# A change to a kernel

A Trainium2 kernel in Tile for eight cores. Each change is traced through the code before it is run; then its result is given, and at the end why.

## The inputs

From the reference program:

~~~python
D_MODEL = 2048
BATCH = 1
SEQ = 512
DEPTH = 1
CHUNK = 64
MIX_WIDTH = D_MODEL
SSM_WIDTH = MIX_WIDTH // 2
POOL_WIDTH = MIX_WIDTH - SSM_WIDTH
SSM_GROUP = 16
SSM_GROUPS = SSM_WIDTH // SSM_GROUP
SSM_STATE = 64
POOL_WINDOWS = (2, 4, 8, 16)
POOL_GROUPS = len(POOL_WINDOWS)
POOL_GROUP = POOL_WIDTH // POOL_GROUPS
D_FF = ((8 * D_MODEL // 3 + 255) // 256) * 256
EPS = 1e-6
DT_MIN = 1e-3
DT_MAX = 1e-1
kernel_name = "hybrid_s5_multiscale_pool_block"
_drawn_inputs = setup_float32
def setup_float32(seed: int = 0) -> dict:
    key = jax.random.key(0)
    ks = jax.random.split(key, 24)
    f32 = jnp.float32
    nrm = lambda k, shape, s: jax.random.normal(k, shape, f32) * s
    gain = lambda k, shape: 1.0 + 0.02 * jax.random.normal(k, shape, f32)
    G, P, H = SSM_GROUPS, SSM_STATE, SSM_GROUP
    lam_im0 = jnp.pi * jnp.arange(P, dtype=f32)
    return {
        "x": jax.random.normal(ks[0], (BATCH, SEQ, D_MODEL), f32),
        "norm_mix": gain(ks[1], (DEPTH, D_MODEL)),
        "w_in": nrm(ks[2], (DEPTH, D_MODEL, MIX_WIDTH), D_MODEL ** -0.5),
        "lambda_re": -0.5 + 0.01 * jax.random.normal(ks[3], (DEPTH, G, P), f32),
        "lambda_im": lam_im0 + 0.01 * jax.random.normal(ks[4], (DEPTH, G, P), f32),
        "log_step": jax.random.uniform(ks[5], (DEPTH, G), f32, math.log(DT_MIN), math.log(DT_MAX)),
        "b_re": nrm(ks[6], (DEPTH, G, P, H), (2.0 * H) ** -0.5),
        "b_im": nrm(ks[7], (DEPTH, G, P, H), (2.0 * H) ** -0.5),
        "c_re": nrm(ks[8], (DEPTH, G, H, P), (2.0 * P) ** -0.5),
        "c_im": nrm(ks[9], (DEPTH, G, H, P), (2.0 * P) ** -0.5),
        "d_skip": nrm(ks[10], (DEPTH, G, H), 1.0),
        "w_glu": nrm(ks[11], (DEPTH, SSM_WIDTH, SSM_WIDTH), SSM_WIDTH ** -0.5),
        "b_glu": nrm(ks[12], (DEPTH, SSM_WIDTH), 0.01),
        "w_pool": nrm(ks[13], (DEPTH, POOL_GROUPS, POOL_GROUP, POOL_GROUP), POOL_GROUP ** -0.5),
        "b_pool": nrm(ks[14], (DEPTH, POOL_GROUPS, POOL_GROUP), 0.01),
        "pool_scale": gain(ks[15], (DEPTH, POOL_WIDTH)),
        "w_out": nrm(ks[16], (DEPTH, MIX_WIDTH, D_MODEL), MIX_WIDTH ** -0.5),
        "norm_ffn": gain(ks[17], (DEPTH, D_MODEL)),
        "w_gate": nrm(ks[18], (DEPTH, D_MODEL, D_FF), D_MODEL ** -0.5),
        "w_up": nrm(ks[19], (DEPTH, D_MODEL, D_FF), D_MODEL ** -0.5),
        "w_down": nrm(ks[20], (DEPTH, D_FF, D_MODEL), D_FF ** -0.5),
        "norm_final": gain(ks[21], (D_MODEL,)),
    }
def setup_float32(seed=0):
    import zlib
    import numpy as np
    out = dict(_drawn_inputs(seed))
    spreads = {}
    factors = {'norm_mix': 4.434,
     'lambda_re': 64.0,
     'lambda_im': 31.0,
     'log_step': 31.904,
     'b_re': 43.608,
     'b_im': 44.04,
     'c_re': 43.84,
     'c_im': 43.552,
     'b_glu': 186.409,
     'b_pool': 8.0,
     'pool_scale': 5.025,
     'norm_ffn': 12.511,
     'norm_final': 21.157}
    for name, (base, spread) in spreads.items():
        noise = np.random.default_rng([zlib.crc32(name.encode()), seed]).standard_normal(out[name].shape)
        drawn = base * np.exp(spread * noise) if base else spread * noise
        out[name] = __import__('jax').numpy.asarray(drawn.astype(out[name].dtype))
    for name, factor in factors.items():
        out[name] = (out[name] * factor).astype(out[name].dtype)
    return out
def setup_inputs():
    return {k: jnp.asarray(v).astype(jnp.bfloat16) for k, v in setup_float32(0).items()}
~~~

## The kernel

This version passes the check below.

~~~python
from contextlib import ExitStack
import ml_dtypes
import numpy as np
import concourse.bass as bass
from concourse import mybir
from concourse.libnrt import PhysicalAddress, logical_to_physical_core_id
from concourse.replica_groups import get_dma_mask_from_physical
F32 = mybir.dt.float32
BF = mybir.dt.bfloat16
ALU = mybir.AluOpType
ACT = mybir.ActivationFunctionType
AX = ("core_a", "core_b", "hbm")
NCH = 64
T = 8
L = 512
D = 2048
DFF = 704
EPS = 1e-6
TWO_PI = 6.283185307179586
C1 = 6.28125
C2 = float(np.float32(0.0019350051879882812))
C3 = TWO_PI - C1 - C2
MAGIC = 12582912.0
def input_shard_spec():
    g = (None, AX)
    return {
        "x": (None, AX, None),
        "w_out": (None, None, AX),
        "w_glu": (None, None, AX),
        "b_glu": g,
        "lambda_re": g + (None,),
        "lambda_im": g + (None,),
        "log_step": g,
        "b_re": g + (None, None),
        "b_im": g + (None, None),
        "c_re": g + (None, None),
        "c_im": g + (None, None),
        "d_skip": g + (None,),
        "norm_ffn": g,
        "w_gate": (None, None, AX),
        "w_up": (None, None, AX),
        "w_down": (None, AX, None),
    }
def _consts():
    p = np.arange(128)
    f = {}
    f["ident"] = np.eye(128)
    f["halves"] = p[:, None] % 64 == p[None, :] % 64
    f["tok"] = p[:, None] % 64 == np.arange(64)[None, :]
    gp = p // 64
    f["gp"] = np.stack([gp == 0, gp == 1, -1.0 * (gp == 0), -1.0 * (gp == 1)], 1)
    cg = (p // 16) % 2
    f["cg"] = np.stack([cg == 0, cg == 1], 1)
    f["mult"] = np.tile(np.concatenate([np.arange(8), 8.0 * np.arange(NCH), np.arange(9)]), (128, 1))
    f["sel"] = np.concatenate([(p[:, None] % 16 + 16 * h) == np.arange(32)[None, :] for h in range(2)], 1)
    f["bd"] = p[:, None] // 16 == p[None, :] // 16
    f["jsum"] = p[:, None] % 16 == p[None, :] % 16
    f["jsum3"] = p[:, None] // 8 == p[None, :] // 8
    f["g16"] = p[:, None] == p[None, :] // 16
    f["g8"] = p[:, None] == p[None, :] % 8
    f["sel3"] = np.concatenate([p[:, None] % 16 * 8 + b == p[None, :] for b in range(8)], 1)
    off, cols, n = {}, [], 0
    for k, v in f.items():
        off[k] = (n, n + v.shape[1])
        n += v.shape[1]
        cols.append(v.astype(np.float32))
    fc = np.concatenate(cols, 1).astype(ml_dtypes.bfloat16)
    band = np.zeros((8, 128, 176), ml_dtypes.bfloat16)
    for r in range(8):
        w = (2, 4, 8, 16)[r // 2]
        d = np.arange(144)[None, :] - p[:, None]
        full = np.where((d >= 0) & (d < w), 1.0 / w, 0.0) - (d == 0)
        band[r, :, 0:144] = full
        cnt = np.minimum(np.arange(1, 17), w)[None, :]
        first = np.where((d[:, :16] >= 0) & (d[:, :16] < w), 1.0 / cnt, 0.0) - (d[:, :16] == 0)
        hi = first.astype(ml_dtypes.bfloat16)
        band[r, :, 144:160] = hi
        band[r, :, 160:176] = first - hi.astype(np.float64)
    late = off["jsum"][0]
    return fc, off, late, band.reshape(1024, 176)
def kernel(tc, ins, outs):
    nc = tc.nc
    mul, add, sub = ALU.mult, ALU.add, ALU.subtract
    fc_np, off, late, band_np = _consts()
    fc_d = nc.inline_tensor(fc_np, name="c_bf")
    band_d = nc.inline_tensor(band_np, name="c_band")
    V, G, S, P, TE = nc.vector, nc.gpsimd, nc.sync, nc.scalar, nc.tensor
    pools = {}
    def open_pool(name, kind="sbuf", **kw):
        es = ExitStack()
        p = es.enter_context((tc.sbuf_pool if kind == "sbuf" else tc.psum_pool)(name=name, bufs=1, **kw))
        pools[name] = p
        return p, es
    KEEP = set("sq wg wu w5 hT00 hT01 hT10 hT11 ho st_own st ff rff xr gfin gfin3 gf8 jsf3 hop3 fc vA vB ones mhalf ones_bf sts rt drt jsf".split())
    PA = set("xo xT_own0 xT_own1 xT0 xT1 xg0 xg1 w_in Zr0 Zi0 junk zm01 zm02 zm03 zm04 zm11 zm12 zm13 zm14 cnr cni bnr bni c20 c21 em chp chr chw smp smr smw vec vecb nmx".split())
    PB = set("wd part0 part1 part2 part3 recv0 recv1 recv2 recv3 yo0 yo1 yo2 yo3 fin0 fin1 fin2 fin3".split())
    PC = set("pl_own pl0 pl1 g_own gT0 gT1 y_own0 y_own1 yT0 yT1 t1 t2 zin z t3 t4 h320 h321 hg0 hg1 hb sg0 sg1".split())
    def t(name, shape, dt=F32, **kw):
        pool = "sb" if name in KEEP else "pa" if name in PA else "pb" if name in PB else "pc" if name in PC else "mid" if "ps2" not in pools else "pb"
        return pools[pool].tile(shape, dt, name=name, **kw)
    sb, es_sb = open_pool("sb")
    mid, es_mid = open_pool("mid")
    pa, es_pa = open_pool("pa")
    manual = ExitStack()
    manual.enter_context(tc.manual_schedule(engines={mybir.EngineType.SP, mybir.EngineType.PE, mybir.EngineType.DVE, mybir.EngineType.Activation, mybir.EngineType.Pool}))
    ones = t("ones", [128, 128])
    V.memset(ones[:], 1.0)
    mhalf = t("mhalf", [128, 4])
    V.memset(mhalf[:], -0.5)
    ones_bf = t("ones_bf", [128, 1], BF)
    V.memset(ones_bf[:], 1.0)
    xo = t("xo", [128, 1024], BF)
    for h, q in ((0, S), (1, P)):
        q.dma_start(out=xo[64 * h:64 * h + 64, :], in_=ins["x"][0, :, 1024 * h:1024 * h + 1024])
    fc = t("fc", [128, fc_np.shape[1]], BF)
    G.dma_start(out=fc[:, 0:407], in_=fc_d[:, 0:407])
    nmx = t("nmx", [16, 128], BF)
    P.dma_start(out=nmx[:], in_=ins["norm_mix"][0].rearrange("(k p) -> k p", p=128))
    vec = t("vec", [12, 128], BF)
    ls = t("ls", [4, 2], BF)
    P.dma_start(out=ls[:], in_=ins["log_step"][0].rearrange("(q g) -> q g", g=2))
    G.dma_start(out=vec[4:8, :], in_=ins["lambda_re"][0].rearrange("(q g) p -> q (g p)", g=2))
    G.dma_start(out=vec[8:12, :], in_=ins["lambda_im"][0].rearrange("(q g) p -> q (g p)", g=2))
    warm = t("warm", [128, 1])
    P.activation(warm[:], ones[:, 0:1], ACT.Exp)
    vecb = t("vecb", [20, 128], BF)
    G.dma_start(out=vecb[0:8, :], in_=ins["b_pool"][0].rearrange("k (e p) -> (k e) p", p=128))
    G.dma_start(out=vecb[8:16, :], in_=ins["pool_scale"][0].rearrange("(k p) -> k p", p=128))
    G.dma_start(out=vecb[16:18, :], in_=ins["norm_ffn"][0].rearrange("(k p) -> k p", p=128))
    G.dma_start(out=vecb[18:19, :], in_=ins["b_glu"][:, :])
    G.dma_start(out=vecb[19:20, :], in_=ins["d_skip"][0].rearrange("g h -> (g h)").unsqueeze(0))
    pid = S.partition_id()
    w_in = t("w_in", [128, 16, 2, 128], BF)
    wsrc = ins["w_in"][0].rearrange("(k p) n -> p k n", p=128)
    S.dma_start(out=w_in[:, :, 0, :], in_=wsrc[:, :, bass.ds(pid * 128, 128)])
    cf = {k: fc[:, a:b] for k, (a, b) in off.items()}
    ident, sel = cf["ident"], cf["sel"]
    cn = [t("cnr", [128, 64], BF), t("cni", [128, 64], BF)]
    bn = [t("bnr", [128, 4, 16], BF), t("bni", [128, 4, 16], BF)]
    for i, nm in enumerate(("re", "im")):
        S.dma_start(out=bn[i][:], in_=ins["b_" + nm][0].rearrange("(q g) p h -> (g p) q h", g=2))
    for i, nm in enumerate(("re", "im")):
        S.dma_start(out=cn[i][:], in_=ins["c_" + nm][0].rearrange("g h p -> (g h) p"))
    wp = t("wp", [128, 8, 256], BF)
    S.dma_start(out=wp[:], in_=ins["w_pool"][0].rearrange("k (e p) d -> p (k e) d", p=128))
    S.dma_start(out=fc[:, 407:late], in_=fc_d[:, 407:late])
    wv_load = S.dma_start(out=w_in[:, :, 1, :], in_=wsrc[:, :, bass.ds(pid * 128 + 1024, 128)])
    band = t("band", [128, 176], BF)
    S.dma_start(out=band[:], in_=band_d[bass.ds(pid * 128, 128), :])
    w_out = t("w_out", [128, 16, 256], BF)
    S.dma_start(out=w_out[:, 8:16], in_=ins["w_out"][0, 1024:2048].rearrange("(k p) n -> p k n", p=128))
    w_glu = t("w_glu", [128, 8, 128], BF)
    S.dma_start(out=w_glu[:], in_=ins["w_glu"][0].rearrange("(k p) n -> p k n", p=128))
    S.dma_start(out=w_out[:, 0:8], in_=ins["w_out"][0, 0:1024].rearrange("(k p) n -> p k n", p=128))
    wg = t("wg", [128, 16, DFF], BF)
    wu = t("wu", [128, 16, DFF], BF)
    w5 = t("w5", [128, 16, 128], BF)
    chain, depth = [], [4]
    def wload(out, in_):
        d = S.dma_start(out=out, in_=in_)
        if len(chain) >= depth[0]:
            tc.add_manual_dep(d.ins, chain[-depth[0]].ins.name, mybir.DependencyInfo(mybir.DependencyClass.Sync, mybir.DependencyReason.DATA), reason="pace")
        chain.append(d)
        return d
    def wsub(nm):
        return ins[nm][0].rearrange("(R e p) n -> p R e n", p=128, e=2)
    def pieces(c0, c1):
        return [(w[:].rearrange("p (R e) n -> p R e n", e=2)[:, R:R + 2, e, c0:c1], wsub(nm)[:, R:R + 2, e, c0:c1]) for e in range(2) for R in range(0, 8, 2) for w, nm in ((wg, "w_gate"), (wu, "w_up"))]
    block = pieces(0, 384)
    for p_ in block[:7]:
        wload(*p_)
    xT_own = [t(f"xT_own{i}", [128, 512], BF) for i in range(2)]
    xT = [t(f"xT{i}", [128, 8, 512], BF) for i in range(2)]
    xr = t("xr", [128, 8, 2, 64], BF)
    hT = [[t(f"hT{i}{k}", [128, 8, 256], BF) for k in range(2)] for i in range(2)]
    ho = t("ho", [128, 8, 8, 16], BF)
    st_own, st = t("st_own", [128, 4]), t("st", [128, 8, 4])
    state = {}
    def collective(shared, n):
        es = ExitStack()
        state["cc"] = es.enter_context(tc.collective(replica_groups=[list(range(8))], shared_outs=[x[:] for x in shared], sems=n))
        state["sems"] = list(state["cc"].sems)
        return es
    def send(dst, src, **kw):
        cc, sem = state["cc"], state["sems"].pop(0)
        inc = cc.remote_dma_broadcast_einops(dst, src, remote_sem=sem, **kw)
        cc.wait_inc(sem, inc, acquire=[dst])
    AGP = "R p f -> S p R f"
    ps, es_ps = open_pool("ps1", "psum")
    cc1 = collective([xT[0], xT[1], xr], 3)
    def r(shape, dt=F32, name="r"):
        return ps.tile(shape, dt, name=name, tag="r", bufs=2)
    def h2(shape, dt=F32, name="h2"):
        return ps.tile(shape, dt, name=name, tag="h2", bufs=2)
    gpf = t("gpf", [128, 6])
    V.tensor_copy(gpf[:, 0:4], cf["gp"])
    V.tensor_copy(gpf[:, 4:6], cf["cg"])
    rho = t("rho", [128, 2, 4, NCH])
    G.memset(rho[:, :, :, 0:1], 0.0)
    junk = t("junk", [128, 1024], BF)
    ssx = t("ssx", [128, 2])
    P.activation(junk[:, 0:512], xo[:, 0:512], ACT.Square, scale=float(D) ** -0.5, accum_out=ssx[:, 0:1])
    halves = t("halves", [128, 128])
    V.tensor_copy(halves[:], cf["halves"])
    V.scalar_tensor_tensor(junk[:, 512:1024], xo[:, 512:1024], 1.0 / D, xo[:, 512:1024], mul, mul, accum_out=ssx[:, 1:2])
    gps = h2([128, 16], BF)
    TE.transpose(gps[:], nmx[:], ident[0:16, 0:16])
    tps = []
    def flip(i):
        tp = r([128, 4, 128], BF)
        for kk in range(4):
            TE.transpose(tp[:, kk, :], xo[:, 512 * i + 128 * kk:512 * i + 128 * kk + 128], ident)
        tps.append(tp[:].rearrange("p k (h t) -> p k h t", h=2))
    flip(0)
    pss = h2([128, 512])
    TE.matmul(pss[:, 0:2], halves[:], ssx[:], start=True, stop=True)
    flip(1)
    gm = t("gm", [128, 16])
    V.tensor_copy(gm[:], gps[:])
    V.tensor_copy(vec[0:4, :].rearrange("q (g p) -> q g p", g=2), ls[:].unsqueeze(2).to_broadcast([4, 2, 64]))
    ms = t("ms", [128, 1])
    pss1 = t("pss1", [128, 1])
    V.tensor_copy(pss1[:], pss[:, 1:2])
    V.scalar_tensor_tensor(ms[:], pss[:, 0:1], EPS, pss1[:], add, add)
    r64 = t("r64", [128, 1])
    G.tensor_tensor(r64[:], ms[:], mhalf[:, 0:1], ALU.pow)
    xraw = t("xraw", [128, 16, 64], BF)
    xg = [t(f"xg{i}", [128, 4, 2, 64]) for i in range(2)]
    gmv = gm[:].rearrange("p (h i k) -> p i k h", h=2, i=2)
    def gained(i):
        V.tensor_tensor(xg[i][:], tps[i], gmv[:, i].unsqueeze(3).to_broadcast([128, 4, 2, 64]), mul)
        P.copy(xraw[:].rearrange("p (h i k) t -> p i k h t", h=2, i=2)[:, i], tps[i])
    gained(0)
    vps = h2([128, 12], BF)
    TE.transpose(vps[:], vec[:], ident[0:12, 0:12])
    dr = t("dr", [128, 64])
    V.tensor_scalar(dr[:], cf["tok"], r64[:], 0.5, mul, mul)
    vA = t("vA", [128, 12])
    V.tensor_copy(vA[:], vps[:])
    lam_r, lam_i = vA[:, 4:8], vA[:, 8:12]
    step = t("step", [128, 4])
    P.activation(step[:], vA[:, 0:4], ACT.Exp)
    lq, l2, inv = t("lq", [128, 4]), t("l2", [128, 4]), t("inv", [128, 4])
    are, th = t("are", [128, 4]), t("th", [128, 4])
    a0, _ = off["mult"]
    em = t("em", [128, 4, 9])
    n0, fr = t("n0", [128, 4]), t("fr", [128, 4])
    def chain1():
        V.tensor_tensor(lq[:], lam_r, lam_r, mul)
        V.tensor_tensor(l2[:], lam_i, lam_i, mul)
        V.tensor_tensor(th[:], lam_i, step[:], mul)
        V.tensor_tensor(are[:], lam_r, step[:], mul)
        V.tensor_scalar(n0[:], th[:], 1.0 / TWO_PI, MAGIC, mul, add)
        V.tensor_tensor(em[:], are[:].unsqueeze(2).to_broadcast([128, 4, 9]), fc[:, a0 + 72:a0 + 81].unsqueeze(1).to_broadcast([128, 4, 9]), mul)
        P.activation(em[:], em[:], ACT.Exp)
    def chain2():
        V.tensor_scalar(n0[:], n0[:], -MAGIC, None, add)
        V.tensor_tensor(lq[:], lq[:], l2[:], add)
        V.scalar_tensor_tensor(fr[:], n0[:], -C1, th[:], mul, add)
        V.reciprocal(inv[:], lq[:])
        V.scalar_tensor_tensor(fr[:], n0[:], -C2, fr[:], mul, add)
    def trig_args(nm, n, mcol, meanwhile=None):
        fl, rn, w = (t(nm + x, [128, 2, 4, n]) for x in "prw")
        V.scalar_tensor_tensor(fl[:, 0], fr[:].unsqueeze(2).to_broadcast([128, 4, n]), 1.0 / TWO_PI, fc[:, mcol:mcol + n].unsqueeze(1).to_broadcast([128, 4, n]), mul, mul)
        if meanwhile:
            meanwhile()
        V.tensor_scalar(fl[:, 1], fl[:, 0], 0.25, None, add)
        V.tensor_scalar(rn[:], fl[:], MAGIC, -MAGIC, add, add)
        V.tensor_tensor(w[:], fl[:], rn[:], sub)
        return w
    def trig_vals(nm, n, w):
        o = t(nm + "o", [128, 2, 4, n])
        P.activation(o[:], w[:], ACT.Sin, scale=6.283185)
        return o
    chain1()
    prx = h2([128, 512])
    TE.matmul(prx[:, 0:64], ones[:], dr[:], start=True, stop=True)
    wsc = ps.tile([128, 4, 512], F32, name="wsc", tag="psB")
    def warm_up(n):
        for _ in range(n):
            TE.matmul(wsc[:, 0], ident, xo[:, 0:512], start=True, stop=True)
    warm_up(6)
    vbp = h2([128, 20], BF)
    TE.transpose(vbp[:], vecb[:], ident[0:20, 0:20])
    warm_up(5)
    rbc = prx[:, 0:64].unsqueeze(1).to_broadcast([128, 8, 64])
    def scaled(i):
        xs = V.tensor_tensor(xT_own[i][:].rearrange("p (k t) -> p k t", t=64), xg[i][:].rearrange("p k h t -> p (k h) t"), rbc, mul)
        send(xT[i][:], xT_own[i][:], repeat=AGP)
        return xs
    scaled(0)
    chain2()
    sm = trig_args("sm", 8, a0, lambda: V.tensor_tensor(xg[1][:], tps[1], gmv[:, 1].unsqueeze(3).to_broadcast([128, 4, 2, 64]), mul))
    scs = trig_vals("sm", 8, sm)
    P.copy(xraw[:].rearrange("p (h i k) t -> p i k h t", h=2, i=2)[:, 1], tps[1])
    vB = t("vB", [128, 20])
    P.copy(vB[:], vbp[:])
    bpool, pscale, gffn, bglu, dsk = vB[:, 0:8], vB[:, 8:16], vB[:, 16:18], vB[:, 18:19], vB[:, 19:20]
    xs = scaled(1)
    send(xr[:], xraw[:].rearrange("d (S m) t -> d S m t", m=2), rearrange="R d S m t -> S d R m t")
    tc.add_manual_dep(wv_load.ins, xs.ins.name, mybir.DependencyInfo(mybir.DependencyClass.Sync, mybir.DependencyReason.DATA), reason="pace")
    pr, pi = t("pr", [128, 4, 8]), t("pi", [128, 4, 8])
    V.tensor_tensor(pr[:], em[:, :, 0:8], scs[:, 1], mul)
    V.tensor_tensor(pi[:], em[:, :, 0:8], scs[:, 0], mul)
    M = [t("Mr", [128, 4, 2]), t("Mi", [128, 4, 2])]
    nr = t("nr", [128, 4])
    qa = [t(f"qa{i}", [128, 4]) for i in range(4)]
    V.tensor_scalar(nr[:], pr[:, :, 1], -1.0, None, add)
    V.tensor_tensor(qa[1][:], pi[:, :, 1], lam_i, mul)
    V.tensor_tensor(qa[2][:], pi[:, :, 1], lam_r, mul)
    V.tensor_tensor(qa[0][:], nr[:], lam_r, mul)
    V.tensor_tensor(qa[3][:], nr[:], lam_i, mul)
    V.tensor_tensor(qa[0][:], qa[0][:], qa[1][:], add)
    V.tensor_tensor(qa[2][:], qa[2][:], qa[3][:], sub)
    V.tensor_tensor(M[0][:, :, 0], qa[0][:], inv[:], mul)
    V.tensor_tensor(M[1][:, :, 0], qa[2][:], inv[:], mul)
    Yc, CT = [t("Yr", [128, 4, 16]), t("Yi", [128, 4, 16])], []
    G.tensor_copy(M[0][:, :, 1], pr[:, :, 1])
    G.tensor_copy(M[1][:, :, 1], pi[:, :, 1])
    ZM = [[t(f"ZM{i}{k}", [128, 8, 4, 2, 16], BF) for k in range(2)] for i in range(2)]
    def cmul(E1, E2, out_r, out_i, ar, ai, br, bi, shape, nm):
        p1, p2, p3, p4 = (t(nm + x, shape) for x in "1234")
        if E1 is E2:
            E1.tensor_tensor(p1[:], ar, br, mul)
            E1.tensor_tensor(p2[:], ai, bi, mul)
            E1.tensor_tensor(out_r, p1[:], p2[:], sub)
            E1.tensor_tensor(p3[:], ar, bi, mul)
            E1.tensor_tensor(p4[:], ai, br, mul)
            E1.tensor_tensor(out_i, p3[:], p4[:], add)
            return
        E2.tensor_tensor(p3[:], ar, bi, mul)
        E1.tensor_tensor(p1[:], ar, br, mul)
        E1.tensor_tensor(p2[:], ai, bi, mul)
        E2.tensor_tensor(p4[:], ai, br, mul)
        E1.tensor_tensor(out_r, p1[:], p2[:], sub)
        E2.tensor_tensor(out_i, p3[:], p4[:], add)
    def zpart(E_, k, yv, masked):
        X = [t(f"Xr{k}", [128, 4, 16]), t(f"Xi{k}", [128, 4, 16])]
        Z = [t(f"Zr{k}", [128, 8, 4, 16], BF), t(f"Zi{k}", [128, 8, 4, 16], BF)]
        mb = [m[:, :, k].unsqueeze(2).to_broadcast([128, 4, 16]) for m in M]
        cmul(E_, E_, X[0][:], X[1][:], mb[0], mb[1], yv[0], yv[1], [128, 4, 16], f"xm{k}")
        pb = [p_[:].rearrange("p q l -> p l q").unsqueeze(3).to_broadcast([128, 8, 4, 16]) for p_ in (pr, pi)]
        xq = [x[:].unsqueeze(1).to_broadcast([128, 8, 4, 16]) for x in X]
        cmul(E_, G, Z[0][:], Z[1][:], pb[0], pb[1], xq[0], xq[1], [128, 8, 4, 16], f"zm{k}")
        def split(i, gps=(0, 1), masked=masked):
            for gp in gps:
                m = gpf[:, gp + (2 if (i and k) else 0):][:, 0:1]
                masked(ZM[i][k][:, :, :, gp, :].rearrange("p l q h -> p (l q) h"), Z[i][:].rearrange("p l q c -> p (l q) c"), m)
        if E_ is V:
            split(0)
            split(1)
        return split
    c2s = [t(f"c2{i}", [128, 2, 64], BF) for i in range(2)]
    for i, c2 in enumerate(c2s):
        for gp in range(2):
            P.activation(c2[:, gp], cn[i][:], ACT.Copy, scale=gpf[:, 4 + gp:5 + gp])
    def flip_c():
        for ci, c2 in enumerate(c2s):
            cps = r([128, 128], BF)
            TE.transpose(cps[:], c2[:].rearrange("p g s -> p (g s)"), ident)
            ct = t(f"CT{ci}", [128, 128], BF)
            P.activation(ct[:], cps[:], ACT.Copy, scale=1.0 if ci == 0 else -1.0)
            CT.append(ct)
    flip_c()
    for i in range(2):
        cv = CT[i][:].rearrange("p (q g h) -> p q g h", q=4, g=2)
        G.tensor_tensor(Yc[i][:], cv[:, :, 0], cv[:, :, 1], add)
    G.tensor_scalar(Yc[1][:], Yc[1][:], -1.0, None, mul)
    zpart(V, 0, [bn[0][:], bn[1][:]], lambda o, x, m: V.tensor_scalar(o, x, m, None, mul))
    chw = trig_args("ch", NCH, a0 + 8)
    wpT = t("wpT", [128, 4, 2, 256], BF)
    def flip_pool(k, dt_):
        tp = r([128, 256], BF)
        for ct in range(2):
            TE.transpose(tp[:, 128 * ct:128 * ct + 128], wp[:, 2 * k + ct, 128 * dt_:128 * dt_ + 128], ident)
        P.activation(wpT[:, k, dt_], tp[:], ACT.Copy, scale=pscale[:, 2 * k + dt_:2 * k + dt_ + 1])
    def xk(i, kk, h):
        return xT[i][:].rearrange("p R (k h t) -> p R k h t", k=4, h=2)[:, :, kk, h, :]
    order = [(i, kk, h) for i in range(2) for kk in range(4) for h in range(2)]
    u = t("u", [128, 512], BF)
    pu = h2([128, 512])
    for n, (i, kk, h) in enumerate(order):
        if 0 < n < 6:
            flip_pool((n - 1) // 2, (n - 1) % 2)
        TE.matmul(pu[:], w_in[:, 8 * h + 4 * i + kk, 0, :], xk(i, kk, h), start=(n == 0), stop=(n == 15))
    P.copy(u[:], pu[:])
    WT = t("WT", [128, 2, 8, 128], BF)
    for i in range(2):
        wps = r([128, 8, 128], BF)
        for l in range(8):
            TE.transpose(wps[:, l, :], ZM[i][0][:, l].rearrange("p q g h -> p (q g h)"), ident)
        P.copy(WT[:, i], wps[:])
    cho = trig_vals("ch", NCH, chw)
    sinc, cosc = cho[:, 0], cho[:, 1]
    Kb = t("Kb", [128, 8, 128], BF)
    bdb = cf["bd"].unsqueeze(1).to_broadcast([128, 4, 128])
    for hf in range(2):
        kps = h2([128, 4, 128])
        for l in range(4):
            for i in range(2):
                TE.matmul(kps[:, l, :], ZM[i][0][:, 4 * hf + l].rearrange("p q g h -> p (q g h)"), CT[i][:], start=(i == 0), stop=(i == 1))
        if hf == 0:
            k0 = t("k0", [128, 128])
            V.tensor_tensor(k0[:], kps[:, 0, :], cf["bd"], mul)
            V.scalar_tensor_tensor(Kb[:, 0, :], ident, dsk, k0[:], mul, add)
            V.tensor_tensor(Kb[:, 1:4], kps[:, 1:4], bdb[:, 0:3], mul)
        else:
            V.tensor_tensor(Kb[:, 4:8], kps[:], bdb, mul)
    P.copy(rho[:, :, :, 1:NCH], em[:, :, 8:9].unsqueeze(1).to_broadcast([128, 2, 4, NCH - 1]))
    psB = ps.tile([128, 4, 512], F32, name="psB", tag="psB")
    u8 = u[:].rearrange("p (c s) -> p c s", s=T)
    for s_ in range(8):
        for i in range(2):
            for q in range(4):
                TE.matmul(psB[:, q, 64 * i:64 * i + 64], WT[32 * q:32 * q + 32, i, 7 - s_, :], u8[32 * q:32 * q + 32, :, s_], start=(s_ == 0 and i == 0), stop=(s_ == 7 and i == 1), tile_position=(32 * q, 0), skip_group_check=True)
    P.activation(warm[:], ones[:, 0:1], ACT.Gelu)
    spare = []
    split1 = zpart(G, 1, [Yc[0][:], Yc[1][:]], lambda o, x, m: P.activation(o, x, ACT.Copy, scale=m))
    split1(0)
    pv = h2([128, 512])
    for n, (i, kk, h) in enumerate(order):
        if n in (6, 9, 12):
            flip_pool((3 + n // 3) // 2, (3 + n // 3) % 2)
        TE.matmul(pv[:], w_in[:, 8 * h + 4 * i + kk, 1, :], xk(i, kk, h), start=(n == 0), stop=(n == 15))
    vT = t("vT", [128, 512], BF)
    P.copy(vT[:], pv[:])
    yps = h2([128, 64, 8])
    def lags(ls):
        for l in ls:
            TE.matmul(yps[:, :, l:8], Kb[:, l, :], u8[:, :, 0:8 - l], start=(l == 0), stop=False, skip_group_check=True)
    lags(range(4))
    split1(1, (0,))
    vtp = r([128, 4, 128], BF)
    for a in range(4):
        TE.transpose(vtp[:, a, :], vT[:, 128 * a:128 * a + 128], ident)
    lags(range(4, 8))
    v_sb = t("v_sb", [128, 4, 128], BF)
    P.copy(v_sb[:], vtp[:])
    spare.append(lambda: split1(1, (1,), lambda o, x, m: V.tensor_scalar(o, x, m, None, mul)))
    cc1.close()
    es_pa.close()
    es_pc = open_pool("pc", reuse_waits="tile")[1]
    pl_own, pl = t("pl_own", [128, 512], BF), [t(f"pl{i}", [128, 8, 256], BF) for i in range(2)]
    g_own = t("g_own", [128, 512], BF)
    gT = [t(f"gT{i}", [128, 8, 256], BF) for i in range(2)]
    y_own = [t(f"y_own{i}", [128, 256], BF) for i in range(2)]
    yT = [t(f"yT{i}", [128, 8, 256], BF) for i in range(2)]
    hg = [t(f"hg{i}", [128, 2, 256], BF) for i in range(2)]
    hb = t("hb", [128, 2, 512], BF)
    cc2 = collective([*pl, *gT, *yT, *hT[0], *hT[1], ho], 11)
    bri = psB[:, :, 0:128].rearrange("p q (i c) -> p i q c", i=2)
    cb = cosc.unsqueeze(1).to_broadcast([128, 2, 4, NCH])
    sbb = sinc.unsqueeze(1).to_broadcast([128, 2, 4, NCH])
    t1, t2 = t("t1", [128, 2, 4, NCH]), t("t2", [128, 2, 4, NCH])
    for i in range(2):
        V.tensor_tensor(t1[:, i], bri[:, i], cosc, mul)
        V.tensor_tensor(t2[:, i], bri[:, i], sinc, mul)
    zin = t("zin", [128, 2, 4, NCH])
    V.tensor_tensor(zin[:, 0], t1[:, 0], t2[:, 1], add)
    V.tensor_tensor(zin[:, 1], t1[:, 1], t2[:, 0], sub)
    z = t("z", [128, 2, 4, NCH])
    V.tensor_tensor_scan(z[:].rearrange("p i q c -> p (i q c)"), rho[:].rearrange("p i q c -> p (i q c)"), zin[:].rearrange("p i q c -> p (i q c)"), 0.0, mul, add)
    t3, t4 = t("t3", [128, 2, 4, NCH]), t("t4", [128, 2, 4, NCH])
    V.tensor_tensor(t3[:], z[:], cb, mul)
    V.tensor_tensor(t4[:], z[:], sbb, mul)
    Sx = [t("Sr", [128, 4, NCH], BF), t("Si", [128, 4, NCH], BF)]
    V.tensor_tensor(Sx[0][:], t3[:, 0], t4[:, 1], sub)
    V.tensor_tensor(Sx[1][:], t3[:, 1], t4[:, 0], add)
    spare[0]()
    for tt in range(8):
        for i in range(2):
            for q in range(4):
                TE.matmul(yps[32 * q:32 * q + 32, 1:64, tt], ZM[i][1][:, tt, q].rearrange("p g h -> p (g h)"), Sx[i][:, q, 0:63], start=False, stop=(tt == 7 and i == 1), tile_position=(0, 32 * q), skip_group_check=True)
    pp = r([128, 512])
    TE.matmul(pp[:, 0:16], v_sb[:, 0, :], band[:, 144:160], start=True, stop=False, skip_group_check=True)
    TE.matmul(pp[:, 0:16], v_sb[:, 0, :], band[:, 160:176], start=False, stop=False, skip_group_check=True)
    TE.matmul(pp[:, 16:144], v_sb[:, 0, :], band[:, 16:144], start=False, stop=False, skip_group_check=True)
    for a in range(1, 4):
        n = min(144, 512 - 128 * a)
        TE.matmul(pp[:, 128 * a:128 * a + n], v_sb[:, a, :], band[:, 0:n], start=False, stop=(a == 3), skip_group_check=True)
    V.tensor_copy(pl_own[:], pp[:])
    def send_pool(hf):
        send(pl[hf][:], pl_own[:, 256 * hf:256 * hf + 256], repeat=AGP)
    yf = yps[:].rearrange("p c s -> p (c s)")
    for hf in range(2):
        P.activation(g_own[:, 256 * hf:256 * hf + 256], yf[:, 256 * hf:256 * hf + 256], ACT.Gelu)
        send(gT[hf][:], g_own[:, 256 * hf:256 * hf + 256], repeat=AGP)
    wf = t("wf", [128, 8, 256], BF)
    for k in range(4):
        fp = r([128, 2, 256])
        for ct in range(2):
            for dt_ in range(2):
                TE.matmul(fp[:, ct], wpT[:, k, dt_, 128 * ct:128 * ct + 128], w_out[:, 8 + 2 * k + dt_, :], start=(dt_ == 0 and ct == 0), stop=(dt_ == 1), skip_group_check=True)
        V.tensor_copy(wf[:, 2 * k:2 * k + 2], fp[:])
    bs = t("bs", [128, 8], BF)
    G.tensor_tensor(bs[:], bpool, pscale, mul)
    bp = r([128, 512])
    for kt in range(2):
        for k in range(8):
            TE.matmul(bp[:, kt:kt + 1], w_out[:, 8 + k, 128 * kt:128 * kt + 128], bs[:, k:k + 1], start=(k == 0), stop=(k == 7))
    bpo = t("bpo", [128, 2])
    V.tensor_copy(bpo[:], bp[:, 0:2])
    def hpool(hf):
        for kt in range(2):
            for k in range(8):
                TE.matmul(H[hf][kt][:], wf[:, k, 128 * kt:128 * kt + 128], pl[hf][:, k, :], start=(k == 0), stop=False, skip_group_check=True)
    H = [[h2([128, 256], name=f"H0{kt}") for kt in range(2)], None]
    ylast = []
    def glu(hf):
        pg = r([128, 256])
        for k in range(8):
            TE.matmul(pg[:], w_glu[:, k, :], gT[hf][:, k, :], start=(k == 0), stop=(k == 7))
        sg = t(f"sg{hf}", [128, 256])
        P.activation(sg[:], pg[:], ACT.Sigmoid, bias=bglu)
        yl = V.tensor_tensor(y_own[hf][:], sg[:], g_own[:, 256 * hf:256 * hf + 256], mul)
        send(yT[hf][:], y_own[hf][:], repeat=AGP)
        ylast.append(yl)
    send_pool(0)
    glu(0)
    send_pool(1)
    glu(1)
    hpool(0)
    h32 = [t(f"h32{i}", [128, 2, 256]) for i in range(2)]
    sq = t("sq", [128, 2, 512], BF)
    for hf in range(2):
        if hf:
            H[1] = [r([128, 256], name=f"H1{kt}") for kt in range(2)]
            hpool(1)
        ts_ = slice(256 * hf, 256 * hf + 256)
        for kt in range(2):
            for k in range(8):
                TE.matmul(H[hf][kt][:], w_out[:, k, 128 * kt:128 * kt + 128], yT[hf][:, k, :], start=False, stop=(k == 7), skip_group_check=True)
            V.scalar_tensor_tensor(h32[hf][:, kt].rearrange("p (R t) -> p R t", t=64), H[hf][kt][:].rearrange("p (R t) -> p R t", t=64), bpo[:, kt:kt + 1], xr[:].rearrange("p R k t -> p k R t")[:, kt, 4 * hf:4 * hf + 4], add, add)
            hgi = V.tensor_scalar(hg[hf][:, kt], h32[hf][:, kt], gffn[:, kt:kt + 1], None, mul)
            send(hT[hf][kt][:], hg[hf][:, kt], repeat=AGP)
            hlast = hgi
            G.tensor_copy(hb[:, kt, ts_], h32[hf][:, kt])
            P.activation(sq[:, kt, ts_], h32[hf][:, kt], ACT.Square)
    send(ho[:], hb[:].rearrange("d k (a S p) -> d (k a) S p", a=4, S=8), rearrange="R d m S p -> S d R m p")
    cc2.close()
    es_ps.close()
    es_pc.close()
    es_mid.close()
    ps, es_ps = open_pool("ps2", "psum", reuse_waits="tile")
    es_pb = open_pool("pb", reuse_waits="tile")[1]
    depth[0] = 6
    for n, p_ in enumerate(block[7:] + pieces(384, DFF)):
        d = wload(*p_)
        if n == 0:
            tc.add_manual_dep(d.ins, hlast.ins.name, mybir.DependencyInfo(mybir.DependencyClass.Sync, mybir.DependencyReason.DATA), reason="pace")
    S.dma_start(out=fc[:, late:], in_=fc_d[:, late:])
    gf8 = t("gf8", [8, 256], BF)
    S.dma_start(out=gf8[:], in_=ins["norm_final"].rearrange("(b n) -> b n", n=256))
    wd = t("wd", [128, 6, D], BF)
    for k in range(5):
        wload(wd[:, k], ins["w_down"][0, 128 * k:128 * k + 128])
    wload(wd[0:64, 5], ins["w_down"][0, 640:704])
    G.memset(wd[64:128, 5], 0.0)
    part = [t(f"part{a}", [128, D], BF) for a in range(4)]
    recv = [t(f"recv{a}", [128, D], BF) for a in range(4)]
    yo = [t(f"yo{a}", [128, 256], BF) for a in range(4)]
    fin = [t(f"fin{a}", [128, 8, 256], BF) for a in range(4)]
    for a in range(4):
        G.memset(fin[a][:], 0.0)
    hop = t("hop", [128, 8, 8, 32], BF)
    G.memset(hop[:], 0.0)
    hop3 = t("hop3", [128, 8, 2, 128], BF)
    G.memset(hop3[:], 0.0)
    cc3 = collective([st, *recv, *fin], 15)
    def f(shape, dt=F32):
        return ps.tile(shape, dt, name="f", tag="f", bufs=6)
    ff = t("ff", [128, 6, 512], BF)
    G.memset(ff[64:128, 5], 0.0)
    rff = t("rff", [128, 512])
    def products(hf, groups, hooks=None):
        tiles, step = {}, 0
        for js in groups:
            tiles.update({j: f([128, 2, 256]) for j in js})
            for kt in range(2):
                for R in range(8):
                    if hooks and step in hooks:
                        hooks[step]()
                    step += 1
                    k = 2 * R + kt
                    st_, sp_ = (kt == 0 and R == 0), (kt == 1 and R == 7)
                    rhs = hT[hf][kt][:, R, :]
                    for j in js:
                        for e, w in ((0, wg), (1, wu)):
                            if j < 5:
                                TE.matmul(tiles[j][:, e], w[:, k, 128 * j:128 * j + 128], rhs, start=st_ and e == 0, stop=sp_, skip_group_check=True)
                            elif e == 0:
                                TE.matmul(tiles[j][:, 0], w5[:, k, :], rhs, start=st_, stop=sp_, skip_group_check=True)
        return tiles
    def gated(hf, tiles):
        ts_ = slice(256 * hf, 256 * hf + 256)
        for j in tiles:
            n = 128 if j < 5 else 64
            gp_ = tiles[j][0:n, 0]
            up_ = tiles[j][:, 1] if j < 5 else tiles[j][64:128, 0]
            gs = pools["pb"].tile([128, 256], F32, name="gs", bufs=3)
            us = pools["pb"].tile([128, 256], F32, name="us", bufs=3)
            sl = pools["pb"].tile([128, 256], F32, name="sl", bufs=3)
            V.tensor_tensor(gs[0:n], gp_, rff[0:n, ts_], mul)
            P.activation(sl[0:n], gs[0:n], ACT.Silu)
            V.tensor_tensor(us[0:n], up_, rff[128 - n:128, ts_], mul)
            G.tensor_tensor(ff[0:n, j, ts_], sl[0:n], us[0:n], mul)
    drt = t("drt", [128, 4, 128])
    def stats():
        stp = f([128, 512])
        for a in range(4):
            for kt in range(2):
                TE.matmul(stp[:, a:a + 1], sq[:, kt, 128 * a:128 * a + 128], ones_bf[:], start=(kt == 0), stop=(kt == 1))
        V.tensor_copy(st_own[:], stp[:, 0:4])
        send(st[:], st_own[:], repeat=AGP)
        sts, rt = t("sts", [128, 4]), t("rt", [128, 4])
        V.tensor_reduce(sts[:], st[:].rearrange("p R a -> p a R"), mybir.AxisListType.X, add)
        V.tensor_scalar(sts[:], sts[:], 1.0 / D, EPS, mul, add)
        G.tensor_tensor(rt[:], sts[:], mhalf[:], ALU.pow)
        V.tensor_tensor(drt[:], cf["ident"].unsqueeze(1).to_broadcast([128, 4, 128]), rt[:].unsqueeze(2).to_broadcast([128, 4, 128]), mul)
    def spread():
        rps = ps.tile([128, 512], F32, name="m", tag="m", bufs=2)
        TE.matmul(rps[:], ones[:], drt[:].rearrange("p a t -> p (a t)"), start=True, stop=True)
        V.tensor_copy(rff[:], rps[:])
        gated(0, first)
        for e, w in ((0, wg), (1, wu)):
            V.tensor_copy(w5[:, :, 64 * e:64 * e + 64], w[:, :, 640:704])
    first = products(0, [(0, 1, 2)], {4: stats})
    gated(0, products(0, [(3, 4), (5,)], {4: spread}))
    gated(1, products(1, [(0, 1, 2)]))
    for h in range(2):
        G.tensor_copy(hop[:].rearrange("d (j h) m c -> d h j m c", h=2)[:, h, :, :, 16 * h:16 * h + 16], ho[:].rearrange("d (j h) m c -> d h j m c", h=2)[:, h])
    for b in range(8):
        G.tensor_copy(hop3[:, b].rearrange("d k (p b) -> d b k p", b=8)[:, b], ho[:, b].rearrange("d (k a) p -> d a k p", a=4)[:, 3])
    gfin, gfin3 = t("gfin", [128, 256], BF), t("gfin3", [128, 256], BF)
    for g, nm in ((gfin, "g16"), (gfin3, "g8")):
        gp_ = ps.tile([128, 256], F32, name="m", tag="m", bufs=2)
        TE.matmul(gp_[:], cf[nm][0:8], gf8[:], start=True, stop=True)
        P.copy(g[:], gp_[:])
    gated(1, products(1, [(3, 4, 5)]))
    jsf, jsf3 = t("jsf", [128, 128]), t("jsf3", [128, 128])
    V.tensor_copy(jsf[:], cf["jsum"])
    V.tensor_copy(jsf3[:], cf["jsum3"])
    yas, sss, rfs = {}, {}, {}
    def evac(a, j, h0, h1, pd, E_):
        E_(part[a][:, 512 * j + 256 * h0:512 * j + 256 * h1], pd[:, 0:256 * (h1 - h0)])
    cuts = [((0, 1536), (1536, 2048))] * 3 + [((0, 1536), (1536, 1792), (1792, 2048))]
    def down(a, j):
        halves_ = [(0, 1), (1, 2)] if (a, j) == (3, 3) else [(0, 2)]
        for h0, h1 in halves_:
            pd = f([128, 512])
            for k in range(6):
                TE.matmul(pd[:, 0:256 * (h1 - h0)], ff[:, k, 128 * a:128 * a + 128], wd[:, k, 512 * j + 256 * h0:512 * j + 256 * h1], start=(k == 0), stop=(k == 5))
            evac(a, j, h0, h1, pd, P.copy if (j % 2 if h1 == 2 and h0 == 0 else h0) else V.tensor_copy)
            for q0, q1 in cuts[a]:
                if q1 == 512 * j + 256 * h1:
                    send(recv[a][:, q0:q1], part[a][:, q0:q1], rearrange="R (S p) f -> S (R p) f")
    def resid(a):
        ya = yas[a] = ps.tile([128, 256], F32, name="m", tag="m", bufs=2)
        for kt in range(2):
            if a == 3:
                for b in range(8):
                    TE.matmul(ya[:, 128 * kt:128 * kt + 128], hop3[:, b, kt, :], ident, start=(kt == 0 and b == 0), stop=False, skip_group_check=True)
                continue
            for h in range(2):
                for j in range(4):
                    TE.matmul(ya[32 * j:32 * j + 32, 128 * kt:128 * kt + 128], hop[:, 2 * j + h, 4 * kt + a, :], ident, start=(kt == 0 and h == 0), stop=False, tile_position=(0, 32 * j), skip_group_check=True)
    def reduce3(b0, b1):
        for b in range(b0, b1):
            TE.matmul(yas[3][:], cf["sel3"][:, 128 * b:128 * b + 128], recv[3][:, 256 * b:256 * b + 256], start=False, stop=(b == 7), skip_group_check=True)
    def reduce(a):
        ya = yas[a]
        if a == 3:
            reduce3(7, 8)
        else:
            for h in range(2):
                for j in range(4):
                    o = 512 * j + 256 * h
                    TE.matmul(ya[32 * j:32 * j + 32, :], sel[:, 32 * h:32 * h + 32], recv[a][:, o:o + 256], start=False, stop=(h == 1), tile_position=(0, 32 * j), skip_group_check=True)
        jk = pools["pb"].tile([128, 256], BF, name="jk", bufs=2)
        ss = sss[a] = t(f"ss{a}", [128, 1])
        P.activation(jk[:], ya[:], ACT.Square, scale=float(D) ** -0.5, accum_out=ss[:])
    def final(a):
        sp = f([128, 512])
        TE.matmul(sp[:, 0:1], (jsf3 if a == 3 else jsf)[:], sss[a][:], start=True, stop=True)
        mf, rf = t(f"mf{a}", [128, 1]), t(f"rf{a}", [128, 1])
        V.tensor_scalar(mf[:], sp[:, 0:1], EPS, None, add)
        G.tensor_tensor(rf[:], mf[:], mhalf[:, 0:1], ALU.pow)
        rfs[a] = rf
    def spread_out(a):
        V.scalar_tensor_tensor(yo[a][:], yas[a][:], rfs[a][:], (gfin3 if a == 3 else gfin)[:], mul, mul)
        cc, sem = state["cc"], state["sems"].pop(0)
        for arm in tc.SwitchCoreId([mybir.EngineType.Pool], n=128):
            rank = arm.logical % 8
            phys = logical_to_physical_core_id(arm.logical - rank, arm.node_id_4)
            to = PhysicalAddress.from_phys(phys, node_id=arm.node_id_4)
            mask = get_dma_mask_from_physical(int(arm), phys)
            while bin(mask).count("1") > 8:
                mask &= mask - 1
            cc.remote_dma(fin[a][:, rank], yo[a][:], remote_sem=sem, pid=to.pnc, routing_id=to.rid, dma_engine_mask=mask)
            if rank == 0:
                cc.wait_inc(sem, 64, acquire=[fin[a][:]])
    def store(a):
        if a == 3:
            for h, q in ((0, S), (1, P)):
                q.dma_start(out=outs[0][0, 384:512, :].rearrange("(R h p) (b n) -> h (p b) R n", h=2, p=8, n=256)[h], in_=fin[a][64 * h:64 * h + 64])
            return
        for b in range(8):
            (P if a == 2 and b % 2 else S).dma_start(out=outs[0][0, 128 * a:128 * a + 128, 256 * b:256 * b + 256].rearrange("(R p) n -> p R n", p=16), in_=fin[a][16 * b:16 * b + 16])
    resid(0)
    for a in range(4):
        for j in range(4):
            if j == 1 and a >= 1:
                resid(a)
            if j == 2 and a >= 1:
                reduce(a - 1)
            if j == 3 and a >= 1:
                final(a - 1)
                if a < 3:
                    spread_out(a - 1)
                    store(a - 1)
            down(a, j)
    spread_out(2)
    reduce3(0, 7)
    reduce(3)
    store(2)
    final(3)
    spread_out(3)
    store(3)
    cc3.close()
    manual.close()
    es_pb.close()
    es_ps.close()
    es_sb.close()
~~~

## The check

Each version is built for the chip and then run in the instruction-level simulator with its race detector on. The run must end, and the outputs must be finite and agree with the reference within bounds. A version can fail by a data race, a semaphore race, a deadlock, NaN or inf, wrong values, a read of memory that it has not written, or a refusal by the build. The simulator fills memory that was never written with NaN and refuses most reads of bytes that still belong to an earlier tile. Tile gives a tile its slot at its first write; tiles of one tag take their slots in the order in which the code first writes them, while other ready work may be reordered; a deadlock over slots is found when the kernel is built.

## Change 1, to the kernel above

~~~diff
--- before.py
+++ after.py
@@ -560,8 +560,6 @@
     recv = [t(f"recv{a}", [128, D], BF) for a in range(4)]
     yo = [t(f"yo{a}", [128, 256], BF) for a in range(4)]
     fin = [t(f"fin{a}", [128, 8, 256], BF) for a in range(4)]
-    for a in range(4):
-        G.memset(fin[a][:], 0.0)
     hop = t("hop", [128, 8, 8, 32], BF)
     G.memset(hop[:], 0.0)
     hop3 = t("hop3", [128, 8, 2, 128], BF)
~~~

### Trace

1. The diff has one hunk. It deletes the loop `for a in range(4): G.memset(fin[a][:], 0.0)`. Touched buffers: `fin0` to `fin3`, each `[128, 8, 256]` BF, 4096 bytes per partition, in pool `pb`. No PSUM bank, shape or index changes. Four Pool-engine writes disappear, with whatever waits for reused space went with them.

2. Neighbours on Pool. The memsets stood between `G.memset(wd[64:128, 5], 0.0)` and `G.memset(hop[:], 0.0)`. Both of those write their own tiles, and neither took data from `fin`. Nothing else on Pool used the removed results, so this place closes.

3. Who else writes `fin`? The only remaining writer is in `spread_out`: `cc.remote_dma(fin[a][:, rank], yo[a][:], remote_sem=sem, pid=to.pnc, routing_id=to.rid, ...)`. Its readers are the DMAs in `store(a)`, with `in_=fin[a][16 * b:16 * b + 16]` for a = 0, 1, 2 and `in_=fin[a][64 * h:64 * h + 64]` for a = 3.

4. Where does that remote write land? `rank = arm.logical % 8` and `phys = logical_to_physical_core_id(arm.logical - rank, ...)`.
   - Logical core 0: rank 0, target logical 0, slice `fin[a][:, 0]`.
   - Logical core 3: rank 3, target 3 - 3 = 0, slice `fin[a][:, 3]`.
   - Logical core 7: rank 7, target 0, slice `fin[a][:, 7]`.
   
   All eight senders address the first core of the group, so this is a gather to one core and not an exchange.

5. Is `fin` complete on rank 0? Slices 0 to 7 each hold `[128, 256]` and together cover all 8 × 256 elements in each of 128 partitions. The rank 0 arm runs `cc.wait_inc(sem, 64, acquire=[fin[a][:]])`. The mask is cut to at most eight bits, and 64 agrees with eight senders of eight increments each. On rank 0 the memset contributed no value that survives, so the output there stays right.

6. What do ranks 1 to 7 hold in `fin`? No sender targets them, and their arm has no `wait_inc`, since that sits under `if rank == 0`. Before the change the zeros of the memset were the only bytes ever put there.

7. Does `store(a)` run only on rank 0? It stands outside `SwitchCoreId`, with no condition on the core: `spread_out(a - 1)` then `store(a - 1)` for a = 1 and 2, then `store(2)` and `store(3)`. So core 3, for example, issues `S.dma_start(out=outs[0][0, 0:128, 0:256]..., in_=fin[0][0:16])` at the first trip (a = 0, b = 0). It reads 16 partitions × 8 × 256 elements that nothing on that core wrote. The last trip, `store(3)`, repeats this for `fin[3]`.

8. Are those bytes fresh, or did an earlier tile hold them? `pb` opens after `pc`, `mid` and `pa` were closed. The tiles named before `fin` take wd 24576, part 16384, recv 16384 and yo 2048 bytes, 59392 in all, so in that order `fin` would cover about 59392 to 75776 from the start of `pb`. The closed `mid` plus `pa` held more than that: in `pa`, xT 16384, w_in 8192 and the eight zm tiles 16384; in `mid`, w_out 8192, ZM 8192, and wp, wf, wpT and WT 4096 each, with many more. Exact placement is not printed. If the region overlaps, the read meets an earlier tile's bytes; if not, it meets memory never written. Either way it is an unwritten read.

9. Could the collective's entry count as the write? `cc3 = collective([st, *recv, *fin], 15)` names `fin` in `shared_outs`, as it does `recv`, which never had a memset. That may settle the slot and the hand-over of the space, so a slot deadlock is not indicated. It puts no data in the bytes. `recv` receives broadcasts on every core through `send`; `fin` does not.

10. Other places: the semaphore counts of `cc3` are unchanged, and `hop`, `hop3` and `ff[64:128, 5]` keep their memsets.

11. Weighing. On seven of eight cores the first `store(0)` reads `fin[0]` with no local or remote write before it, on every schedule. The refused read comes first; NaN in those cores' output would be the next form of the same fault. The forecast is a failure by reading unwritten or foreign bytes.

Verdict before the run: it reads memory that it has not written, or goes out of bounds (chance of passing: 6 in 100).

### Result

The version read memory that it had not written, or went out of bounds.

~~~text
concourse.bass_interp.WorkerFailure: Worker process crashed during simulation: 2 (exit code 1), 3 (exit code 1), 5 (exit code 1), 6 (exit code 1), 8 (exit code 1)
Worker 2 raised RuntimeError: Attempt to read data for sbuf tensor fin0_943 (id: 165) accessed memory that's potentially conflicting with
- pl0_599 (line 100, id: 123)
- pl1_600 (line 100, id: 124)
~~~

## Trying a fix

Steps 7 and 8 found it. Worker 2's refused `fin0_943` read fits `store(0)` reading a tile that only rank 0 receives; its bytes still belong to `pl0_599` and `pl1_600` of the closed pool `pc`. Every rank's `fin[a]` needs real data, as `gT` gets.

~~~diff
--- before.py
+++ after.py
@@ -687,15 +687,5 @@
     def spread_out(a):
         V.scalar_tensor_tensor(yo[a][:], yas[a][:], rfs[a][:], (gfin3 if a == 3 else gfin)[:], mul, mul)
-        cc, sem = state["cc"], state["sems"].pop(0)
-        for arm in tc.SwitchCoreId([mybir.EngineType.Pool], n=128):
-            rank = arm.logical % 8
-            phys = logical_to_physical_core_id(arm.logical - rank, arm.node_id_4)
-            to = PhysicalAddress.from_phys(phys, node_id=arm.node_id_4)
-            mask = get_dma_mask_from_physical(int(arm), phys)
-            while bin(mask).count("1") > 8:
-                mask &= mask - 1
-            cc.remote_dma(fin[a][:, rank], yo[a][:], remote_sem=sem, pid=to.pnc, routing_id=to.rid, dma_engine_mask=mask)
-            if rank == 0:
-                cc.wait_inc(sem, 64, acquire=[fin[a][:]])
+        send(fin[a][:], yo[a][:], repeat=AGP)
     def store(a):
         if a == 3:
~~~

`send` fills all eight slices of `fin[a]` on every rank and makes `store(a)` wait for them. Shapes match the `gT` broadcast, one semaphore per `a` is still taken, and no space is added. The sender index already picks the token rows in `recv`, so slices keep their order. The remaining risk is that ranks 1 to 7 now store the full result instead of zeros, which the check may treat differently. Chance of passing: 84 in 100.

The patched version passed the check.

The pass confirms that filling all eight slices of `fin[a]` on every rank removes the unwritten read. It cures the fault without a fill. The cause's "Every rank's `fin[a]` needs real data" is too strong: ranks 1 to 7 held only memset zeros in the passing kernel. The patch gives up the gather to one core, and those ranks now store the full result. On the token rows: in the broadcast into `recv` the receiver's index `S` picks them, and that same core is then the sender of the `fin` slice. The patched version was not run on a chip.

## Why change 1 failed

The deciding rule is the check's: most reads of bytes that still belong to an earlier tile are refused, this one among them. That a writer is missing comes from the code.

Before the change, the local memset of each `fin[a]` gave the stores on the seven cores outside the gather defined bytes to read. The gather itself covered only the first core of the group.

On a chip, seven cores would copy stale bytes into their `outs[0]`. Whether anything uses those outputs is not printed, so the harm is unclear; this was not run.

The trace in hindsight. The forecast of the trace was right. Steps 4, 6 and 7 decided it and hold: the receiver is one core, while the stores run on all. The recounts hold: 24576 + 16384 + 16384 + 2048 = 59392, plus four `fin` tiles of 4096 is 75776; eight senders times eight is 64.

Step 8 rested on unprinted placement and left open never-written memory or an earlier tile. The message settles that for an earlier tile, from `pc`, a pool whose tiles step 8 did not list. The failing run showed no NaN, the form that step 11 put second. The patched version passed, so no second fault showed behind the first.

To carry over. When a fill of a gather's destination is removed, list per core who writes that buffer and who reads it: if the only writers beside the fill are remote writes that target one core but the store runs on all, the fill is the only writer on the rest.
